# A change to a kernel

A Trainium2 kernel in raw Bass for eight cores. Each change is traced through the code before it is run; then its result is given, and at the end why.

## The inputs

From the reference program:

~~~python
D_MODEL = 1024
BATCH = 4
SEQ = 4096
DEPTH = 1
CTX_LEN = 256
GRID_W = 64
HG_HEADS = 8
HG_HEAD_DIM = 128
HG_WIDTH = HG_HEADS * HG_HEAD_DIM
CONV_WIDTH = 1024
CONV_K = 3
MIX_WIDTH = HG_WIDTH + CONV_WIDTH
HG_COLS = 5 * HG_WIDTH
CONV_COLS = 4 * CONV_WIDTH
IN_COLS = HG_COLS + CONV_COLS
CHUNK = 64
EPS = 1e-6
def setup_inputs(seed: int = 0) -> dict:
    key = jax.random.key(seed)
    ks = jax.random.split(key, 13)
    f32 = jnp.float32
    x = jax.random.normal(ks[0], (BATCH, SEQ, D_MODEL), f32)
    c = jax.random.normal(ks[1], (BATCH, D_MODEL), f32)
    ctx = jax.random.normal(ks[2], (BATCH, CTX_LEN, D_MODEL), f32)
    c_ctx = jax.random.normal(ks[3], (D_MODEL,), f32)
    norm_w = 1.0 + 0.02 * jax.random.normal(ks[4], (DEPTH, D_MODEL), f32)
    w_ada = 0.5 * D_MODEL ** -0.5 * jax.random.normal(ks[5], (DEPTH, D_MODEL, 3 * D_MODEL), f32)
    b_ada = 0.02 * jax.random.normal(ks[6], (DEPTH, 3 * D_MODEL), f32)
    w_in = D_MODEL ** -0.5 * jax.random.normal(ks[7], (DEPTH, D_MODEL, IN_COLS), f32)
    hg_lb_logits = 0.1 * jax.random.normal(ks[8], (2, DEPTH + 1, HG_WIDTH), f32)
    hg_onorm_w = 1.0 + 0.02 * jax.random.normal(ks[9], (DEPTH, HG_HEAD_DIM), f32)
    conv_w = CONV_K ** -0.5 * jax.random.normal(ks[10], (DEPTH, CONV_K, CONV_WIDTH), f32)
    w_out = MIX_WIDTH ** -0.5 * jax.random.normal(ks[11], (DEPTH, MIX_WIDTH, D_MODEL), f32)
    final_norm_w = 1.0 + 0.02 * jax.random.normal(ks[12], (D_MODEL,), f32)
    return {'x': x, 'c': c, 'ctx': ctx, 'c_ctx': c_ctx, 'norm_w': norm_w, 'w_ada': w_ada,
            'b_ada': b_ada, 'w_in': w_in, 'hg_lb_logits': hg_lb_logits, 'hg_onorm_w': hg_onorm_w,
            'conv_w': conv_w, 'w_out': w_out, 'final_norm_w': final_norm_w}
~~~

## The kernel

This version passes the check below. Parts that the changes do not touch are left out, as marked.

~~~python
import numpy as np
from contextlib import ExitStack
import concourse.bass as bass
import concourse.mybir as mybir
from concourse.bass_utils import run_bass_kernel_spmd
F32 = mybir.dt.float32
BF16 = mybir.dt.bfloat16
AF = mybir.ActivationFunctionType
ALU = mybir.AluOpType
EPS = 1e-6
class Cfg:
    def __init__(self, D=1024, NH=8, NCC=8, T_OWN=2048, T_PRE=2048, T_CTX=256, GRID_W=64):
        self.D, self.NH, self.NCC = D, NH, NCC
# ... lines 14 to 19 left out
def build(cfg):
    D, NH, NCC, KD, NM = cfg.D, cfg.NH, cfg.NCC, cfg.KD, cfg.NM
    T_OWN, T_PRE, T_CTX = cfg.T_OWN, cfg.T_PRE, cfg.T_CTX
    HALF, NHALF = cfg.HALF, cfg.NHALF
    NBO, NBP = T_OWN // 512, T_PRE // 512
    NCO, NCP, NCX = T_OWN // 128, T_PRE // 128, T_CTX // 128
# ... lines 26 to 40 left out
    wout_d = dt("w_out", [128, NM * D])
    fw_d = dt("fw_bc", [128, D])
    out_d = dt("out", [T_OWN, D], "ExternalOutput")
    pe, act, dve, pool, sp = nc.tensor, nc.scalar, nc.vector, nc.gpsimd, nc.sync
    with ExitStack() as es:
        names = """d_lbl d_misc d_fw d_c d_wada0 d_wada1 d_gb d_x0 d_x1 d_x2 d_x3 d_x4 d_x5 d_x6 d_x7
            d_wp0 d_wp1 d_wh0 d_wh1 d_wc0 d_wc1 d_wo0 d_wo1 d_wo2 d_wo3 d_xr0 d_xr1 d_xr2 d_out0 d_out1 d_out2
            g_const g_ones g_lf v_lb a_lb a_c v_c p_ada v_mod v_gate a_sq0 a_ln a_rstd v_xs p_xT a_ev v_ev
            p_z a_sg p_v v_v a_lf v_sc v_e1 a_e1 a_eb v_kh p_kT v_kt p_P v_S
# ... lines 50 to 62 stand in the diff
        modsb = sb(es, "modsb", [128, 2 * KD, 2]); gvec = sb(es, "gvec", [128, KD, 2])
        lbl = sb(es, "lbl", [128, 2, 2, NH]); lbd = sb(es, "lbd", [128, 2, NH])
        oml = sb(es, "oml", [128, 2, NH]); noml = sb(es, "noml", [128, 2, NH])
        onw = sb(es, "onw", [128, 1]); convw = sb(es, "convw", [128, 3, NCC])
        normw = sb(es, "normw", [128, KD]); badafm = sb(es, "badafm", [128, 2 * KD])
        ones_b = sb(es, "ones_b", [128, 128], BF16)
        pb = [es.enter_context(nc.psum_tensor(f"pb{i}", [128, 512], F32)) for i in range(8)]
# ... lines 70 to 84 left out
        for (xd, hT, TT, which, tbase) in segs:
# ... lines 86 to 95 left out
        def consts_pool(e):
            n = 0
            def step(inst):
                return inst.then_inc(S["g_const"], 1)
            step(e.memset(ident_f[:], 0.0))
            e.wait_ge(S["g_const"], 1)
            step(e.affine_select(out=ident_f[:], in_=ident_f[:], pattern=[[-1, 128]], compare_op=ALU.not_equal,
                                 fill=1.0, base=0, channel_multiplier=1))
            e.wait_ge(S["g_const"], 2)
            step(e.tensor_copy(out=ident_b[:], in_=ident_f[:]))
            step(e.memset(maskA, 1.0))
            step(e.memset(maskB, 1.0))
            step(e.memset(scanmask[:], 1.0))
            step(e.memset(ones_b[:], 1.0))
            e.wait_ge(S["g_const"], 7)
            step(e.affine_select(out=maskA, in_=maskA, pattern=[[1, 128]], compare_op=ALU.is_ge,
# ... lines 112 to 118 stand in the diff
            e.dma_start(out=convw[:].rearrange("p a b -> p (a b)"), in_=convw_d[:, :]).then_inc(S["d_misc"], 16)
            e.dma_start(out=normw[:], in_=normw_d[:, :]).then_inc(S["d_misc"], 16)
            e.dma_start(out=badafm[:], in_=badafm_d[:, :]).then_inc(S["d_misc"], 16)
# ... lines 122 to 132 left out
        def stageA_pe(e):
            e.wait_ge(S["v_c"], 2)
            for kind in range(2):
                e.wait_ge(S[f"d_wada{kind}"], 16)
                for jo in range(KD):
                    col = (kind * KD + jo) * 2
                    for ji in range(KD):
                        mm = e.matmul(pb[6][:, col:col + 2], lhsT=wada_sb[kind][:, ji, jo * 128:(jo + 1) * 128],
                                      rhs=sc2[:, ji, :], start=(ji == 0), stop=(ji == KD - 1))
                mm.then_inc(S["p_ada"], 1)
            e.wait_ge(S["d_wada0"], 32)
            for hf in range(NHALF):
                for ji in range(KD):
                    mm = e.matmul(pb[4 + hf][:, 0:HALF], lhsT=screp[:, ji, :], rhs=wada_sb[0][:, ji, hf * HALF:(hf + 1) * HALF],
# ... lines 147 to 159 left out
        def stageA_act(e):
# ... lines 161 to 165 left out
            for gi, (xd, hT, which, xi0, t0, G) in enumerate(xgroups):
# ... lines 167 to 175 left out
                for j in range(0, KD, 2):
                    e.wait_ge(S["p_xT"], gi * KD + j + 1)
                    e.activation(out=hT_slice(hT, j, t0, G), in_=pb[0][:, 0:G * 128], func=AF.Identity,
                                 scale=gvec[:, j, which:which + 1], bias=modsb[:, j, which:which + 1]).then_inc(S["a_ev"], 1)
# ... lines 180 to 233 left out
        for hd in range(NH):
# ... lines 235 to 243 left out
        def stageB_pe(e):
            after_stageA(e)
            def state_part(gi, grp):
# ... lines 247 to 253 left out
                for bi, (hd, wg, hT, tok0, n, form, ld, si, vbuf, vt0, first, nv) in enumerate(grp):
# ... lines 255 to 260 left out
                    for i in range(nch):
                        mm = e.matmul(pb[5 + bi][:, 0:128], lhsT=ktokb[jj % 4][:, i, :], rhs=vbuf[:, vt0 + i, :],
                                      start=(i == 0), stop=(i == nch - 1))
                    mm.then_inc(S["p_P"], 1)
            for gi, grp in enumerate(all_groups):
                for bi, (hd, wg, hT, tok0, n, form, ld, si, vbuf, vt0, first, nv) in enumerate(grp):
# ... lines 267 to 271 left out
                    for j in range(KD):
                        mm = e.matmul(pb[jj % 4][:, 0:n], lhsT=wp[hd % 2][:, wg, j, :], rhs=hT[:, j, tok0:tok0 + n],
                                      start=(j == 0), stop=(j == KD - 1))
                    mm.then_inc(S["p_z"], 1)
                    if nv is not None:
                        if hd * NVJ + nv > 0:
                            e.wait_ge(S["v_v"], hd * NVJ + nv)
                        for i in range(n // 128):
                            for j in range(KD):
                                mm = e.matmul(pb[4][:, i * 128:(i + 1) * 128], lhsT=hT[:, j, tok0 + i * 128:tok0 + (i + 1) * 128],
# ... lines 282 to 286 left out
        def stageB_act(e):
            after_stageA(e)
            for gi, grp in enumerate(all_groups):
# ... lines 290 to 295 left out
                for bi, (hd, wg, hT, tok0, n, form, ld, si, vbuf, vt0, first, nv) in enumerate(grp):
# ... lines 297 to 300 left out
                    e.activation(out=lft[jj % 4][:, 1:n + 1], in_=sgt[jj % 4][:, 0:n], func=AF.Ln,
                                 scale=noml[:, ld, hd:hd + 1], bias=1.0).then_inc(S["a_lf"], 1)
# ... lines 303 to 313 left out
        def stageB_dve(e):
# ... lines 315 to 334 left out
            for gi, grp in enumerate(all_groups):
# ... lines 336 to 362 left out
                for bi, (hd, wg, hT, tok0, n, form, ld, si, vbuf, vt0, first, nv) in enumerate(grp):
# ... lines 364 to 367 left out
                    e.scalar_tensor_tensor(out=khat[jj % 4][:, 0:n], in0=sgt[jj % 4][:, 0:n], scalar=oml[:, ld, hd:hd + 1],
                                           in1=bbt[jj % 4][:, 0:n], op0=ALU.mult, op1=ALU.mult).then_inc(S["v_kh"], 1)
# ... lines 370 to 392 left out
        U1 = NH * NBO
        ymixT = sb(es, "ymixT", [128, NM, T_OWN], BF16)
        wh = [sb(es, f"wh{i}", [128, 5 * KD * 128], BF16) for i in range(2)]
        wc = [sb(es, f"wc{i}", [128, 4 * KD * 128], BF16) for i in range(2)]
# ... lines 397 to 410 stand in the diff
        vh = sb(es, "vh", [128, NCO, 128], BF16)
        SpF = sb(es, "SpF", [128, NCO, 128], BF16); SpG = sb(es, "SpG", [128, 4, 128], BF16)
        kt = sb(es, "kt", [128, 8, 128], BF16)
        UF = sb(es, "UF", [128, 2, 128]); UG = sb(es, "UG", [128, 2, 128])
        am = sb(es, "am", [128, 2, 2, 2, 128], BF16)
        sq = sb(es, "sq", [128, 512], BF16)
        rs = sb(es, "rs", [128, 512])
        PRJ = pb[0:4]
        KT = pb[4][:, :].bitcast(BF16)
# ... lines 420 to 425 stand in the diff
            return 3 - t % 4 if (t // 4) % 2 else t % 4
        def dF(hd):
            return 0 if hd % 2 else 1
# ... lines 429 to 433 left out
        for s in range(NS):
            n, m, t = s, s - 1, s - 4
            kinds = []
            if s < NE:
                P1, CV = n < U1, 0 <= m < U1
# ... lines 439 to 450 left out
        def bank_of(kind, i):
            return PRJ[ring_at[(kind, i)] % 4]
# ... lines 453 to 458 left out
        wog = [wh[0][:, 0:4 * D]] + [hT_own[:, b, :, :].rearrange("p j t -> p (j t)") for b in range(3)]
        wo4 = [w.rearrange("p (m d) -> p m d", m=4) for w in wog]
        hT3 = hT_own[:, 3, :, :].rearrange("p j t -> p (j t)")
# ... lines 462 to 468 stand in the diff
        tiles = [4 * blk2(U1 - 4 + j) + i for j in range(4) for i in range(4)]
        MORD = list(range(NH - 1)) + list(range(NH, NM)) + [NH - 1]
        def stageC_pe(e):
            after_stageB(e)
            def proj(kind, i, w, b):
                bank = take_bank(e, kind, i)
                for j in range(KD):
                    mm = e.matmul(bank[:, :], lhsT=w[:, j, :], rhs=hT_own[:, b, j, :], start=(j == 0), stop=(j == KD - 1))
                mm.then_inc(S["p_" + kind], 1)
            def keysT(s, n, t):
                if s > 1:
                    e.wait_ge(S["a_kt"], s - 1)
                if t >= 0:
                    e.wait_ge(S["v_k"], 2 * unit_of(t) + 2)
                    for x in range(4):
                        c = 4 * blk2(t) + x
                        tr = e.transpose(out=KT[:, x * 128:(x + 1) * 128], in_=kh[:, 1 - dF(t // 4), c * 128:(c + 1) * 128], identity=ident_b[:])
                if n < U1:
                    e.wait_ge(S["v_k"], 2 * n + 1)
                    for x in range(4):
# ... lines 489 to 512 stand in the diff
                if 2 * t + p > 0:
                    e.wait_ge(S["v_m"], 2 * t + p)
                for x in range(2):
                    c = 4 * blk2(t) + 2 * p + x
                    for d in range(2):
                        mm = e.matmul(AT[:, (2 * x + d) * 128:(2 * x + d + 1) * 128], lhsT=kh[:, d, c * 128:(c + 1) * 128],
                                      rhs=qh[:, d, c * 128:(c + 1) * 128], start=True, stop=True)
                mm.then_inc(S["p_AT"], 1)
            def heads_out(t):
                hd, dG = t // 4, 1 - dF(t // 4)
                e.wait_ge(S["v_m"], 2 * t + 2)
                e.wait_ge(S["g_SF"], 4 * (unit_of(t) + 1))
                if t > 0:
                    e.wait_ge(S["v_fin"], t)
                for k, c in enumerate(order(dG, blk2(t))):
                    x = c % 4
                    o = OO[:, x * 128:(x + 1) * 128]
                    cs = slice(c * 128, (c + 1) * 128)
                    e.matmul(o, lhsT=vh[:, c, :], rhs=am[:, x // 2, x % 2, 0, :], start=True, stop=False)
                    e.matmul(o, lhsT=vh[:, c, :], rhs=am[:, x // 2, x % 2, 1, :], start=False, stop=False)
                    e.matmul(o, lhsT=SpF[:, c, :], rhs=qh[:, 1 - dG, cs], start=False, stop=False)
                    e.wait_ge(S["g_SG"], 4 * t + k + 1)
                    mm = e.matmul(o, lhsT=SpG[:, k, :], rhs=qh[:, dG, cs], start=False, stop=True)
                mm.then_inc(S["p_o"], 1)
            def sumsq(t):
                bank = take_bank(e, "one", t)
                e.wait_ge(S["a_sq"], t + 1)
                e.matmul(bank[:, :], lhsT=ones_b[:], rhs=sq[:], start=True, stop=True).then_inc(S["p_one"], 1)
            for s in range(NE):
                n, m, t = s, s - 1, s - 4
                P1, CV = n < U1, 0 <= m < U1
                if P1:
                    hd, b, w = n // 4, blk1(n), wh4[(n // 4) % 2]
                    if n % 4 == 0:
                        e.wait_ge(S[f"d_wh{hd % 2}"], 16 * (hd // 2 + 1))
                if CV:
                    cc, bm, wv = m // 4, blk1(m), wc4[(m // 4) % 2]
# ... lines 550 to 552 left out
                if P1:
                    proj("g", n, w[:, 3], b)
                if n >= 1:
# ... lines 556 to 568 stand in the diff
                    scores(t, 1)
                if CV:
                    proj("h", m, wv[:, 0], bm)
                if P1:
                    bank = take_bank(e, "v", n)
                    for x in range(4):
                        for j in range(KD):
                            mm = e.matmul(bank[:, x * 128:(x + 1) * 128], lhsT=hT_own[:, b, j, x * 128:(x + 1) * 128],
                                          rhs=w[:, 4, j, :], start=(j == 0), stop=(j == KD - 1))
                    mm.then_inc(S["p_v2"], 1)
# ... lines 579 to 586 left out
            for s in range(NE, NS):
                j, t = s - NE, s - 4
                P2 = t < U1
                for x in range(8):
                    q = 8 * j + x
                    i, hf = tiles[q // 2], q % 2
                    bank = take_bank(e, "out", q)
                    for k, mi in enumerate(MORD):
                        if q == 0 and mi % 4 == 0:
                            e.wait_ge(S[f"d_wo{mi // 4}"], 16)
                        if q == 0 and mi == NM - 1:
                            e.wait_ge(S["g_yc"], U1)
                        if x == 0 and mi == NH - 1:
                            e.wait_ge(S["g_y"], U1 - 3 + j)
                        mm = e.matmul(bank[:, :], lhsT=ymixT[:, mi, i * 128:(i + 1) * 128], rhs=wo4[mi // 4][:, mi % 4, hf * HALF:(hf + 1) * HALF],
                                      start=(k == 0), stop=(k == NM - 1))
                    mm.then_inc(S["p_out"], 1)
# ... lines 604 to 611 stand in the diff
                        heads_out(t)
                    if P2 and x == 4:
                        sumsq(t)
        def stageC_act(e):
            after_stageB(e)
            def keys_copy(s, n, t):
                e.wait_ge(S["p_kT2"], s)
                if n > 0 and s > 1:
                    e.wait_ge(S["p_PF"], min(n, U1))
                if t > 0:
                    e.wait_ge(S["p_PG"], t)
                lo, hi = (0 if t >= 0 else 4), (8 if n < U1 else 4)
                e.activation(out=kt[:, lo:hi, :], in_=KT[:, lo * 128:hi * 128].rearrange("p (a b) -> p a b", b=128), func=AF.Copy).then_inc(S["a_kt"], 1)
            def squares(t):
                e.wait_ge(S["p_o"], t + 1)
                if t > 0:
                    e.wait_ge(S["p_one"], t)
                e.activation(out=sq[:], in_=OO[:, :], func=AF.Square).then_inc(S["a_sq"], 1)
            def rstd_heads(t):
                e.wait_ge(S["p_one"], t + 1)
                if t > 0:
                    e.wait_ge(S["g_y"], t)
                e.activation(out=rs[:], in_=bank_of("one", t)[:, :], func=AF.Ln, scale=1.0 / 128, bias=EPS).then_inc(S["a_rl"], 1)
                e.wait_ge(S["a_rl"], t + 1)
                e.activation(out=rs[:], in_=rs[:], func=AF.Exp, scale=-0.5).then_inc(S["a_rs"], 1)
            for s in range(NE):
                n, m, t = s, s - 1, s - 4
                P1, CV = n < U1, 0 <= m < U1
                hd, b = n // 4, blk1(n)
                if CV:
                    e.wait_ge(S["p_gt"], m + 1)
                    if m >= 2:
                        e.wait_ge(S["g_yc"], m - 1)
                    e.activation(out=cgt[m % 2][:], in_=bank_of("gt", m)[:, :], func=AF.Sigmoid).then_inc(S["a_sgt"], 1)
                if P1:
                    e.wait_ge(S["p_g"], n + 1)
                    if n > 0:
                        e.wait_ge(S["v_sil"], n)
                    e.activation(out=sgg[:], in_=bank_of("g", n)[:, :], func=AF.Sigmoid).then_inc(S["a_sgg"], 1)
                if n >= 1:
                    keys_copy(s, n - 1, t)
                if P1:
                    e.wait_ge(S["p_z0"], n + 1)
                    if n > 0:
                        e.wait_ge(S["v_k"], 2 * n)
                    e.activation(out=sg[:, 0, :], in_=bank_of("z0", n)[:, :], func=AF.Sigmoid, scale=-1.0).then_inc(S["a_s0"], 1)
                    e.wait_ge(S["p_z1"], n + 1)
                    e.activation(out=sg[:, 1, :], in_=bank_of("z1", n)[:, :], func=AF.Sigmoid, scale=-1.0).then_inc(S["a_s1"], 1)
                    if n > 0:
# ... lines 661 to 670 stand in the diff
                if CV:
                    e.wait_ge(S["p_h"], m + 1)
# ... lines 673 to 678 stand in the diff
                    e.wait_ge(S["p_v2"], n + 1)
                    if t >= 0:
                        e.wait_ge(S["p_o"], t + 1)
                    e.activation(out=vh[:, 4 * b:4 * b + 4, :], in_=bank_of("v", n)[:, :].rearrange("p (a b) -> p a b", b=128),
                                 func=AF.Copy).then_inc(S["a_v"], 1)
                    e.wait_ge(S["v_sF"], n + 1)
                    if n >= 2:
                        e.wait_ge(S["v_UF"], 4 * (n - 1))
                        e.wait_ge(S["g_SF"], 4 * (n - 1))
                    e.activation(out=rF[n % 2][:], in_=sF[n % 2][:], func=AF.Exp).then_inc(S["a_rF"], 1)
                    if n % 4 == 3:
                        e.wait_ge(S["v_sG"], hd + 1)
                        if hd >= 2:
# ... lines 692 to 707 stand in the diff
                i, k = tiles[p], p % 3
                e.wait_ge(S["g_yx"], p + 1)
                if p == 0:
                    e.wait_ge(S["p_bg"], U1)
                e.activation(out=junk3, in_=yt[k], func=AF.Square, accum_out=fs[:, 0, p:p + 1]).then_inc(S["a_fsq"], 1)
                e.wait_ge(S["a_fsq"], p + 1)
                e.activation(out=fs[:, 1, p:p + 1], in_=fs[:, 0, p:p + 1], func=AF.Ln, scale=1.0 / D, bias=EPS).then_inc(S["a_fln"], 1)
                e.wait_ge(S["a_fln"], p + 1)
                e.activation(out=fs[:, 2, p:p + 1], in_=fs[:, 1, p:p + 1], func=AF.Exp, scale=-0.5).then_inc(S["a_frs"], 1)
# ... lines 717 to 730 left out
        def stageC_dve(e):
            after_stageB(e)
            e.wait_ge(S["g_const"], 9)
            e.wait_ge(S["g_bb"], 3)
            u3 = u[:].rearrange("p (r t) -> p r t", t=GW)
            a3 = acc[:].rearrange("p (r t) -> p r t", t=GW)
            def states_F(n):
# ... lines 738 to 740 left out
                for k, c in enumerate(order(dF(hd), blk1(n))):
                    v = 4 * n + k
                    cur = Sst[:, 2 * hd + dF(hd), :] if v % 16 == 0 else UF[:, (v - 1) % 2, :]
                    if v >= 2:
                        e.wait_ge(S["g_SF"], v)
                    if v > 0:
                        e.wait_ge(S["v_UF"], v)
                    e.scalar_tensor_tensor(out=UF[:, v % 2, :], in0=cur, scalar=rF[n % 2][:, c % 4:c % 4 + 1],
                                           in1=PP[:, (c % 4) * 128:(c % 4 + 1) * 128], op0=ALU.mult, op1=ALU.add).then_inc(S["v_UF"], 1)
            def states_G(t):
                hd = t // 4
                e.wait_ge(S["p_PG"], t + 1)
                e.wait_ge(S["a_rG"], hd + 1)
                for k, c in enumerate(order(1 - dF(hd), blk2(t))):
                    v = 4 * t + k
                    cur = Sst[:, 2 * hd + 1 - dF(hd), :] if v % 16 == 0 else UG[:, (v - 1) % 2, :]
                    if v >= 2:
                        e.wait_ge(S["g_SG"], v)
                    if v > 0:
                        e.wait_ge(S["v_UG"], v)
                    e.scalar_tensor_tensor(out=UG[:, v % 2, :], in0=cur, scalar=rG[hd % 2][:, c:c + 1],
                                           in1=PP[:, (c % 4) * 128:(c % 4 + 1) * 128], op0=ALU.mult, op1=ALU.add).then_inc(S["v_UG"], 1)
            def mask_scores(t, p):
                e.wait_ge(S["p_AT"], 2 * t + p + 1)
                if t > 0:
                    e.wait_ge(S["p_o"], t)
                e.tensor_tensor(out=am[:, p].rearrange("p x d c -> p x (d c)"), in0=AT[:, :].rearrange("p (x y) -> p x y", x=2),
                                in1=mask2[:].rearrange("p (o a) b -> p o (a b)", o=1).to_broadcast([128, 2, 256]),
                                op=ALU.mult).then_inc(S["v_m"], 1)
            def finish(t):
                e.wait_ge(S["a_rs"], t + 1)
# ... lines 772 to 805 stand in the diff
                    e.wait_ge(S["a_sgt"], m + 1)
                    e.tensor_tensor(out=cgt[m % 2][:], in0=bank_of("gt", m)[:, :], in1=cgt[m % 2][:], op=ALU.mult).then_inc(S["v_t2"], 1)
                if P1:
                    e.wait_ge(S["a_sgg"], n + 1)
# ... lines 810 to 850 stand in the diff
                if hf == 0 and p >= 3:
                    e.wait_ge(S["v_ot"], p - 2)
                e.tensor_tensor(out=yt[p % 3][:, hf * HALF:(hf + 1) * HALF], in0=bank_of("out", q)[:, 0:HALF],
                                in1=gate_bc[:, hf * HALF:(hf + 1) * HALF], op=ALU.mult).then_inc(S["v_yt"], 1)
            def scaled(p):
                if p == 0:
                    e.wait_ge(S["d_fw"], 16)
                if p < 3:
                    e.wait_ge(S["p_bg"], U1)
# ... lines 860 to 862 left out
                e.scalar_tensor_tensor(out=ot[p % 3], in0=yt[p % 3], scalar=fs[:, 2, p:p + 1], in1=fw_bc,
                                       op0=ALU.mult, op1=ALU.mult).then_inc(S["v_ot"], 1)
# ... lines 865 to 867 left out
            e.wait_ge(S["p_v2"], U1)
            e.wait_ge(S["g_q"], 2 * U1)
            for s in range(NE, NS):
                j, t = s - NE, s - 4
                P2 = t < U1
                gated(4 * j, 0)
                if j > 0:
# ... lines 875 to 882 stand in the diff
                scaled(4 * j)
                gated(4 * j + 1, 1)
# ... lines 885 to 892 left out
            scaled(NCO - 1)
        def stageC_pool(e):
# ... lines 895 to 899 left out
            def load_wo(g):
                e.dma_start(out=wog[g], in_=wout_d[:, 4 * g * D:4 * (g + 1) * D], max_dma_last_dim=4096).then_inc(S[f"d_wo{g}"], 16)
# ... lines 902 to 908 stand in the diff
            def states_F(n):
                hd = n // 4
# ... lines 911 to 913 left out
                for k, c in enumerate(order(dF(hd), blk1(n))):
                    v = 4 * n + k
                    cur = Sst[:, 2 * hd + dF(hd), :] if v % 16 == 0 else UF[:, (v - 1) % 2, :]
                    if v % 16 != 0:
                        e.wait_ge(S["v_UF"], v)
                    e.tensor_scalar(out=SpF[:, c, :], in0=cur, scalar1=rF[n % 2][:, c % 4:c % 4 + 1], scalar2=0.0,
                                    op0=ALU.mult, op1=ALU.add).then_inc(S["g_SF"], 1)
            def states_G(t):
                hd = t // 4
                e.wait_ge(S["a_rG"], hd + 1)
                if t > 0:
                    e.wait_ge(S["p_o"], t)
                for k, c in enumerate(order(1 - dF(hd), blk2(t))):
                    v = 4 * t + k
                    cur = Sst[:, 2 * hd + 1 - dF(hd), :] if v % 16 == 0 else UG[:, (v - 1) % 2, :]
                    if v % 16 != 0:
                        e.wait_ge(S["v_UG"], v)
                    e.tensor_scalar(out=SpG[:, k, :], in0=cur, scalar1=rG[hd % 2][:, c:c + 1], scalar2=0.0,
                                    op0=ALU.mult, op1=ALU.add).then_inc(S["g_SG"], 1)
            def gate_out(t):
                hd, tk = t // 4, slice(blk2(t) * 512, (blk2(t) + 1) * 512)
                e.wait_ge(S["v_fin"], t + 1)
                e.tensor_tensor(out=ymixT[:, hd, tk], in0=rs[:], in1=ymixT[:, hd, tk], op=ALU.mult).then_inc(S["g_y"], 1)
            def conv_out(m):
                tk = slice(blk1(m) * 512, (blk1(m) + 1) * 512)
                e.wait_ge(S["v_t3"], m + 1)
# ... lines 940 to 955 stand in the diff
                hd, b = n // 4, blk1(n)
                if n % 4 == 1 and n >= 5 and hd + 1 < NH:
                    e.wait_ge(S["p_v2"], 4 * hd)
                    load_wh(hd + 1)
                if s % 4 == 2 and s >= 6 and (s - 2) // 4 + 1 < NCC:
                    e.wait_ge(S["p_bg"], 4 * ((s - 2) // 4))
                    load_wc((s - 2) // 4 + 1)
                if s == U1 - 3:
                    e.wait_ge(S["p_v2"], U1 - 4)
                    load_wo(0)
                if s >= U1 - 2:
# ... lines 967 to 995 stand in the diff
                e.tensor_tensor(out=yt[p % 3], in0=yt[p % 3], in1=xr[p % 3], op=ALU.add).then_inc(S["g_yx"], 1)
            conv_out(U1 - 1)
            gate_out(NE - 5)
            for s in range(NE, NS):
                j, t = s - NE, s - 4
                P2 = t < U1
# ... lines 1002 to 1011 left out
        def stageC_sp(e):
            after_stageB(e)
            e.wait_ge(S["v_k"], 2 * U1)
            e.dma_start(out=fw_bc, in_=fw_d[:, :]).then_inc(S["d_fw"], 16)
            def load_x(p):
                i = tiles[p]
                if p >= 3:
                    e.wait_ge(S["g_yx"], p - 2)
                elif p < 2:
                    e.wait_ge(S["p_bg"], U1 - 4)
# ... lines 1022 to 1040 left out
def host_prep(cfg, inp, b, s, HGW, CW):
    D, NH, NCC, KD, NM = cfg.D, cfg.NH, cfg.NCC, cfg.KD, cfg.NM
# ... lines 1043 to 1079 left out
    for hd in range(NH):
        h0 = hd * 128
        wpre[hd, :, 0], wpre[hd, :, 1], wpre[hd, :, 2] = grp(o_zA + h0), grp(o_zB + h0), grp(o_i + h0)
        for gi, off in enumerate([o_q, o_zA, o_zB, o_g, o_i]):
# ... lines 1084 to 1117 left out
~~~

## The check

Each version is built for the chip and then run in the instruction-level simulator with its race detector on. The run must end, and the outputs must be finite and agree with the reference within bounds. A version can fail by a data race, a semaphore race, a deadlock, NaN or inf, wrong values, a read of memory that it has not written, or a refusal by the build. The simulator fills memory that was never written with NaN and refuses most reads of bytes that still belong to an earlier tile.

## Change 1, to the kernel above

~~~diff
--- before.py
+++ after.py
@@ -50,13 +50,13 @@
             p_gt p_g p_z0 p_z1 p_q p_h p_v2 p_cg p_one p_bg p_kT2 p_PF p_PG p_AT p_o p_out
             a_sgt a_sgg a_kt a_s0 a_s1 a_ln2 a_q a_hs a_sq a_v a_rF a_rG a_ep a_en a_rl a_rs a_fsq a_fln a_frs
             v_k v_c1 v_c2 v_t2 v_t3 v_sil v_fin v_UF v_UG v_m v_sc2 v_mr v_sF v_sG v_u v_yt v_ot
-            g_bb g_q g_yc g_SF g_SG g_y g_sub g_acc g_yx""".split()
+            g_bb g_q g_yc g_SF g_SG g_y g_pad g_acc g_yx""".split()
         S = {n: es.enter_context(nc.semaphore(n)) for n in names}
         sb = lambda st, n, s, d=F32: st.enter_context(nc.sbuf_tensor("s_" + n, s, d))
         ident_f = sb(es, "ident_f", [128, 128]); ident_b = sb(es, "ident_b", [128, 128], BF16)
         mask2 = sb(es, "mask2", [128, 2, 128])
         maskA = mask2[:, 0, :]; maskB = mask2[:, 1, :]
-        scanmask = sb(es, "scanmask", [128, 516])
+        scanmask = sb(es, "scanmask", [128, 260])
         hT_own = sb(es, "hT_own", [128, NBO, KD, 512], BF16)
         Sst = sb(es, "Sst", [128, 2 * NH, 128])
         gate_bc = sb(es, "gate_bc", [128, D])
@@ -112,7 +112,7 @@
                                  fill=0.0, base=0, channel_multiplier=-1))
             step(e.affine_select(out=maskB, in_=maskB, pattern=[[-1, 128]], compare_op=ALU.is_ge,
                                  fill=0.0, base=0, channel_multiplier=1))
-            step(e.memset(scanmask[:].rearrange("p (c t) -> p c t", t=129)[:, :, 0:1], 0.0))
+            step(e.memset(scanmask[:].rearrange("p (c t) -> p c t", t=65)[:, :, 0:1], 0.0))
         def stageA_sp(e):
             e.dma_start(out=lbl[:].rearrange("p a b c -> p (a b c)"), in_=lbl_d[:, :]).then_inc(S["d_lbl"], 16)
             e.dma_start(out=onw[:], in_=onw_d[:, :]).then_inc(S["d_misc"], 16)
@@ -397,14 +397,13 @@
         wh4 = [t[:].rearrange("p (g j c) -> p g j c", g=5, j=KD) for t in wh]
         wc4 = [t[:].rearrange("p (g j c) -> p g j c", g=4, j=KD) for t in wc]
         sg = sb(es, "sg", [128, 2, 512])
-        BB = sb(es, "BB", [128, 2, 4, 129])
+        BB = sb(es, "BB", [128, 2, 524])
         EP = sb(es, "EP", [128, 2, 512])
-        EN = BB[:].rearrange("p a b c -> p (a b c)")[:, 0:1024].rearrange("p (a b) -> p a b", a=2)
         qf = sb(es, "qf", [128, 512])
         sgg = sb(es, "sgg", [128, 512])
         u = sb(es, "u", [128, 512]); acc = sb(es, "acc", [128, 512])
         cgt = [sb(es, f"cgt{i}", [128, 512]) for i in range(2)]
-        mid = sb(es, "mid", [128, 2, NCO + 2]); rest = sb(es, "rest", [128, 2, NCO + 2])
+        nmid = sb(es, "nmid", [128, 2, NCO + 2]); rest = sb(es, "rest", [128, 2, NCO + 2])
         sF = [sb(es, f"sF{i}", [128, 4]) for i in range(2)]; rF = [sb(es, f"rF{i}", [128, 4]) for i in range(2)]
         sG = sb(es, "sG", [128, NCO]); rG = [sb(es, f"rG{i}", [128, NCO]) for i in range(2)]
         kh = sb(es, "kh", [128, 2, T_OWN], BF16); qh = sb(es, "qh", [128, 2, T_OWN], BF16)
@@ -420,6 +419,16 @@
         PP, AT, OO = pb[5], pb[6], pb[7]
         NS = U1 + 5
         NE = U1 + 1
+        HB = 261
+        def lf_view(k):
+            return BB[:, k, 0:2 * HB + 2].rearrange("p (h s) -> p h s", s=HB + 1)[:, :, 0:260].rearrange("p h (c t) -> p h c t", t=65)[:, :, :, 0:64]
+        def b_view(k, d):
+            return BB[:, k, 1 - d:1 - d + 2 * HB].rearrange("p (h s) -> p h s", s=HB)[:, :, 0:260].rearrange("p h (c t) -> p h c t", t=65)[:, :, :, 0:64]
+        def b_col(k, base):
+            return BB[:, k, base:base + 260].rearrange("p (c t) -> p c t", t=65)[:, :, 0] if base + 260 <= 524 else \
+                BB[:, k, base - 64:base + 196].rearrange("p (c t) -> p c t", t=65)[:, :, 64]
+        def by_half(ap):
+            return ap.rearrange("p (c h t) -> p h c t", h=2, t=64)
         def blk1(n):
             return n % 4 if (n // 4) % 2 else 3 - n % 4
         def blk2(t):
@@ -462,7 +471,7 @@
         yt = [wh[1][:, 0:2 * D].bitcast(F32), wh[1][:, 2 * D:4 * D].bitcast(F32), hT3[:, 0:2 * D].bitcast(F32)]
         junk3 = hT3[:, 2 * D:4 * D].bitcast(F32)
         xr = [wc[0][:, 0:2 * D].bitcast(F32), wc[0][:, 2 * D:4 * D].bitcast(F32),
-              BB[:].rearrange("p a b c -> p (a b c)")[:, 0:D]]
+              BB[:].rearrange("p a b -> p (a b)")[:, 0:D]]
         ot = [wc[1][:, 0:2 * D].bitcast(F32), wc[1][:, 2 * D:4 * D].bitcast(F32), EP[:].rearrange("p a b -> p (a b)")]
         fw_bc = sg[:].rearrange("p a b -> p (a b)")
         fs = sb(es, "fs", [128, 3, NCO])
@@ -489,24 +498,22 @@
                         c = 4 * blk1(n) + x
                         tr = e.transpose(out=KT[:, (4 + x) * 128:(5 + x) * 128], in_=kh[:, dF(n // 4), c * 128:(c + 1) * 128], identity=ident_b[:])
                 tr.then_inc(S["p_kT2"], 1)
+            def outer_G(n, t):
+                e.wait_ge(S["a_kt"], t + 4)
+                e.wait_ge(S["v_UF"], min(4 * n, 4 * U1))
+                for x in range(4):
+                    mm = e.matmul(PP[:, x * 128:(x + 1) * 128], lhsT=kt[:, x, :], rhs=vh[:, 4 * blk2(t) + x, :], start=True, stop=True)
+                mm.then_inc(S["p_PG"], 1)
             def outer_F(n, t):
                 e.wait_ge(S["a_kt"], n + 1)
                 e.wait_ge(S["a_v"], n + 1)
-                if t > 0:
-                    e.wait_ge(S["v_UG"], 4 * t)
+                if t >= 0:
+                    e.wait_ge(S["v_UG"], 4 * t + 4)
                 if n > 0:
                     e.wait_ge(S["v_UF"], 4 * n)
                 for x in range(4):
                     mm = e.matmul(PP[:, x * 128:(x + 1) * 128], lhsT=kt[:, 4 + x, :], rhs=vh[:, 4 * blk1(n) + x, :], start=True, stop=True)
                 mm.then_inc(S["p_PF"], 1)
-            def outer_G(n, t):
-                e.wait_ge(S["a_kt"], t + 4)
-                e.wait_ge(S["v_UF"], min(4 * (n + 1), 4 * U1))
-                if t > 0:
-                    e.wait_ge(S["v_UG"], 4 * t)
-                for x in range(4):
-                    mm = e.matmul(PP[:, x * 128:(x + 1) * 128], lhsT=kt[:, x, :], rhs=vh[:, 4 * blk2(t) + x, :], start=True, stop=True)
-                mm.then_inc(S["p_PG"], 1)
             def scores(t, p):
                 e.wait_ge(S["v_k"], 2 * unit_of(t) + 2)
                 e.wait_ge(S["g_q"], 2 * unit_of(t) + 2)
@@ -556,13 +563,14 @@
                     keysT(s, n - 1, t)
                 if P1:
                     proj("z0", n, w[:, 1 + dF(hd)], b)
-                if n >= 1:
-                    outer_F(n - 1, t)
+                if t >= 0:
+                    outer_G(n - 1, t)
                 if P1:
                     proj("z1", n, w[:, 2 - dF(hd)], b)
                 if t >= 0:
                     scores(t, 0)
-                    outer_G(n - 1, t)
+                if n >= 1:
+                    outer_F(n - 1, t)
                 if P1:
                     proj("q", n, w[:, 0], b)
                 if t >= 0:
@@ -604,8 +612,8 @@
                     if P2 and x == 0:
                         keysT(s, U1, t)
                     if P2 and x == 1:
+                        outer_G(U1, t)
                         scores(t, 0)
-                        outer_G(U1, t)
                     if P2 and x == 2:
                         scores(t, 1)
                     if P2 and x == 3:
@@ -661,10 +669,12 @@
                         e.wait_ge(S["g_q"], 2 * n)
                     else:
                         e.wait_ge(S["g_bb"], 3)
+                    if n > 0:
+                        e.wait_ge(S["g_pad"], 2 * n)
                     for k in range(2):
                         d = dF(hd) if k == 0 else 1 - dF(hd)
                         e.wait_ge(S[f"a_s{k}"], n + 1)
-                        e.activation(out=BB[:, k, :, 1:129], in_=sg[:, k, :].rearrange("p (c t) -> p c t", t=128), func=AF.Ln,
+                        e.activation(out=lf_view(k), in_=by_half(sg[:, k, :]), func=AF.Ln,
                                      scale=noml[:, d, hd:hd + 1], bias=1.0).then_inc(S["a_ln2"], 1)
                     e.wait_ge(S["p_q"], n + 1)
                     e.activation(out=qf[:], in_=bank_of("q", n)[:, :], func=AF.Copy).then_inc(S["a_q"], 1)
@@ -673,6 +683,14 @@
                     if m > 0:
                         e.wait_ge(S["v_c2"], m)
                     e.activation(out=u[:], in_=bank_of("h", m)[:, :], func=AF.Copy).then_inc(S["a_hs"], 1)
+                if P1:
+                    for k in range(2):
+                        d = dF(hd) if k == 0 else 1 - dF(hd)
+                        e.wait_ge(S["v_sc2"], 4 * n + 2 * k + 2)
+                        e.activation(out=by_half(EP[:, k, :]), in_=b_view(k, d), func=AF.Exp).then_inc(S["a_ep"], 1)
+                        e.wait_ge(S["v_mr"], 4 * n + 2 * k + 2)
+                        e.wait_ge(S["a_ep"], 2 * n + k + 1)
+                        e.activation(out=b_view(k, d), in_=b_view(k, d), func=AF.Exp, scale=-1.0).then_inc(S["a_en"], 1)
                 if t >= 0:
                     squares(t)
                 if P1:
@@ -692,16 +710,6 @@
                             e.wait_ge(S["v_UG"], 16 * (hd - 1))
                             e.wait_ge(S["g_SG"], 16 * (hd - 1))
                         e.activation(out=rG[hd % 2][:], in_=sG[:], func=AF.Exp).then_inc(S["a_rG"], 1)
-                    e.wait_ge(S["g_sub"], 2 * n + 2)
-                    for k in range(2):
-                        off = 1 if (dF(hd) if k == 0 else 1 - dF(hd)) == 0 else 0
-                        e.activation(out=EP[:, k, :].rearrange("p (c t) -> p c t", t=128), in_=BB[:, k, :, off:off + 128],
-                                     func=AF.Exp).then_inc(S["a_ep"], 1)
-                    e.wait_ge(S["a_ep"], 2 * n + 2)
-                    for k in range(2):
-                        off = 1 if (dF(hd) if k == 0 else 1 - dF(hd)) == 0 else 0
-                        e.activation(out=BB[:, k, :, off:off + 128], in_=BB[:, k, :, off:off + 128],
-                                     func=AF.Exp, scale=-1.0).then_inc(S["a_en"], 1)
                 if t >= 0:
                     rstd_heads(t)
             def rstd_rows(p):
@@ -772,34 +780,30 @@
                 e.scalar_tensor_tensor(out=rs[:], in0=OO[:, :], scalar=onw[:, 0:1], in1=rs[:], op0=ALU.mult, op1=ALU.mult).then_inc(S["v_fin"], 1)
             def keys(n):
                 hd = n // 4
-                e.wait_ge(S["a_en"], 2 * n + 2)
                 if n >= 4:
                     e.wait_ge(S["p_AT"], 2 * (n - 4) + 2)
                     e.wait_ge(S["p_kT2"], n)
                 for k in range(2):
                     d = dF(hd) if k == 0 else 1 - dF(hd)
-                    off = 1 - d
-                    dec = EP[:, k, :].rearrange("p (c t) -> p c t", t=128) if d == 1 else BB[:, k, :, off:off + 128]
-                    e.scalar_tensor_tensor(out=kh[:, d, blk1(n) * 512:(blk1(n) + 1) * 512].rearrange("p (c t) -> p c t", t=128),
-                                           in0=sg[:, k, :].rearrange("p (c t) -> p c t", t=128), scalar=oml[:, d, hd:hd + 1],
-                                           in1=dec, op0=ALU.mult, op1=ALU.mult).then_inc(S["v_k"], 1)
+                    e.wait_ge(S["a_en"], 2 * n + k + 1)
+                    e.scalar_tensor_tensor(out=by_half(kh[:, d, blk1(n) * 512:(blk1(n) + 1) * 512]), in0=by_half(sg[:, k, :]),
+                                           scalar=oml[:, d, hd:hd + 1], in1=by_half(EP[:, k, :]) if d == 1 else b_view(k, d),
+                                           op0=ALU.mult, op1=ALU.mult).then_inc(S["v_k"], 1)
             def taps(m):
                 cc = m // 4
+                e.wait_ge(S["p_bg"], m + 1)
+                e.wait_ge(S["v_t2"], m + 1)
+                e.tensor_tensor(out=cgt[m % 2][:], in0=bank_of("bg", m)[:, :], in1=cgt[m % 2][:], op=ALU.mult).then_inc(S["v_t3"], 1)
                 e.wait_ge(S["g_acc"], m + 1)
                 e.scalar_tensor_tensor(out=a3[:, :, 1:GW], in0=u3[:, :, 0:GW - 1], scalar=convw[:, 0, cc:cc + 1], in1=a3[:, :, 1:GW],
                                        op0=ALU.mult, op1=ALU.add).then_inc(S["v_c1"], 1)
                 e.wait_ge(S["v_c1"], m + 1)
                 e.scalar_tensor_tensor(out=a3[:, :, 0:GW - 1], in0=u3[:, :, 1:GW], scalar=convw[:, 2, cc:cc + 1], in1=a3[:, :, 0:GW - 1],
                                        op0=ALU.mult, op1=ALU.add).then_inc(S["v_c2"], 1)
-                e.wait_ge(S["p_bg"], m + 1)
-                e.wait_ge(S["v_t2"], m + 1)
-                e.tensor_tensor(out=cgt[m % 2][:], in0=bank_of("bg", m)[:, :], in1=cgt[m % 2][:], op=ALU.mult).then_inc(S["v_t3"], 1)
             for s in range(NE):
                 n, m, t = s, s - 1, s - 4
                 P1, CV = n < U1, 0 <= m < U1
                 hd, b = n // 4, blk1(n)
-                if n >= 1:
-                    keys(n - 1)
                 if m >= 1:
                     taps(m - 1)
                 if CV:
@@ -810,41 +814,44 @@
                     e.tensor_tensor(out=ymixT[:, hd, b * 512:(b + 1) * 512], in0=bank_of("g", n)[:, :], in1=sgg[:], op=ALU.mult).then_inc(S["v_sil"], 1)
                 if t >= 1:
                     finish(t - 1)
+                if t >= 0:
+                    states_G(t)
+                    mask_scores(t, 0)
                 if n >= 1:
                     states_F(n - 1)
                 if t >= 0:
-                    mask_scores(t, 0)
-                    states_G(t)
                     mask_scores(t, 1)
                 if P1:
                     for k in range(2):
                         e.wait_ge(S["a_ln2"], 2 * n + k + 1)
-                        X = BB[:, k].rearrange("p c t -> p (c t)")
-                        e.tensor_tensor_scan(out=X, data0=X, data1=scanmask[:, :], initial=0.0, op0=ALU.add, op1=ALU.mult).then_inc(S["v_sc2"], 1)
-                        e.wait_ge(S["v_sc2"], 2 * n + k + 1)
-                        e.tensor_copy(out=mid[:, k, 1 + 4 * b:5 + 4 * b], in_=BB[:, k, :, 64]).then_inc(S["v_mr"], 1)
-                        e.tensor_tensor(out=rest[:, k, 1 + 4 * b:5 + 4 * b], in0=BB[:, k, :, 128], in1=BB[:, k, :, 64],
-                                        op=ALU.subtract).then_inc(S["v_mr"], 1)
+                        X0, X1 = BB[:, k, 0:260][:, ::-1], BB[:, k, HB:HB + 260]
+                        e.tensor_tensor_scan(out=X0, data0=scanmask[:, :], data1=X0, initial=0.0, op0=ALU.mult, op1=ALU.subtract).then_inc(S["v_sc2"], 1)
+                        e.tensor_tensor_scan(out=X1, data0=scanmask[:, :], data1=X1, initial=0.0, op0=ALU.mult, op1=ALU.add).then_inc(S["v_sc2"], 1)
+                        e.wait_ge(S["v_sc2"], 4 * n + 2 * k + 2)
+                        e.tensor_copy(out=nmid[:, k, 1 + 4 * b:5 + 4 * b], in_=b_col(k, 0)).then_inc(S["v_mr"], 1)
+                        e.tensor_copy(out=rest[:, k, 1 + 4 * b:5 + 4 * b], in_=b_col(k, HB + 64)).then_inc(S["v_mr"], 1)
                     e.wait_ge(S["v_mr"], 4 * n + 4)
                     if n >= 2:
                         e.wait_ge(S["a_rF"], n - 1)
                     if dF(hd) == 0:
-                        e.tensor_tensor(out=sF[n % 2][:], in0=mid[:, 0, 1 + 4 * b:5 + 4 * b], in1=rest[:, 0, 4 * b:4 * b + 4],
-                                        op=ALU.add).then_inc(S["v_sF"], 1)
+                        e.tensor_tensor(out=sF[n % 2][:], in0=rest[:, 0, 4 * b:4 * b + 4], in1=nmid[:, 0, 1 + 4 * b:5 + 4 * b],
+                                        op=ALU.subtract).then_inc(S["v_sF"], 1)
                     else:
-                        e.tensor_tensor(out=sF[n % 2][:], in0=rest[:, 0, 1 + 4 * b:5 + 4 * b], in1=mid[:, 0, 2 + 4 * b:6 + 4 * b],
-                                        op=ALU.add).then_inc(S["v_sF"], 1)
+                        e.tensor_tensor(out=sF[n % 2][:], in0=rest[:, 0, 1 + 4 * b:5 + 4 * b], in1=nmid[:, 0, 2 + 4 * b:6 + 4 * b],
+                                        op=ALU.subtract).then_inc(S["v_sF"], 1)
                     if n % 4 == 3:
                         if hd > 0:
                             e.wait_ge(S["a_rG"], hd)
                         if dF(hd) == 1:
-                            e.tensor_tensor(out=sG[:], in0=mid[:, 1, 1:NCO + 1], in1=rest[:, 1, 0:NCO], op=ALU.add).then_inc(S["v_sG"], 1)
+                            e.tensor_tensor(out=sG[:], in0=rest[:, 1, 0:NCO], in1=nmid[:, 1, 1:NCO + 1], op=ALU.subtract).then_inc(S["v_sG"], 1)
                         else:
-                            e.tensor_tensor(out=sG[:], in0=rest[:, 1, 1:NCO + 1], in1=mid[:, 1, 2:NCO + 2], op=ALU.add).then_inc(S["v_sG"], 1)
+                            e.tensor_tensor(out=sG[:], in0=rest[:, 1, 1:NCO + 1], in1=nmid[:, 1, 2:NCO + 2], op=ALU.subtract).then_inc(S["v_sG"], 1)
                 if CV:
                     e.wait_ge(S["p_cg"], m + 1)
                     e.wait_ge(S["a_hs"], m + 1)
                     e.tensor_tensor(out=u[:], in0=bank_of("cg", m)[:, :], in1=u[:], op=ALU.mult).then_inc(S["v_u"], 1)
+                if P1:
+                    keys(n)
             def gated(p, hf):
                 q = 2 * p + hf
                 e.wait_ge(S["p_out"], q + 1)
@@ -875,8 +882,8 @@
                     scaled(4 * j - 1)
                 gated(4 * j, 1)
                 if P2:
+                    states_G(t)
                     mask_scores(t, 0)
-                    states_G(t)
                 gated(4 * j + 1, 0)
                 if P2:
                     mask_scores(t, 1)
@@ -902,7 +909,7 @@
             load_wh(0)
             load_wc(0)
             e.memset(BB[:], 0.0).then_inc(S["g_bb"], 1)
-            e.memset(mid[:], 0.0).then_inc(S["g_bb"], 1)
+            e.memset(nmid[:], 0.0).then_inc(S["g_bb"], 1)
             e.memset(rest[:], 0.0).then_inc(S["g_bb"], 1)
             load_wh(1)
             load_wc(1)
@@ -940,16 +947,17 @@
                 e.tensor_tensor(out=ymixT[:, NH + m // 4, tk], in0=acc[:], in1=cgt[m % 2][:], op=ALU.mult).then_inc(S["g_yc"], 1)
             def queries(n):
                 hd, b = n // 4, blk1(n)
-                e.wait_ge(S["a_en"], 2 * n + 2)
+                e.wait_ge(S["v_k"], 2 * n + 2)
                 e.wait_ge(S["a_q"], n + 1)
                 if n >= 4:
                     e.wait_ge(S["p_o"], n - 3)
                 for k in range(2):
                     d = dF(hd) if k == 0 else 1 - dF(hd)
-                    off = 1 - d
-                    dec = EP[:, k, :].rearrange("p (c t) -> p c t", t=128) if d == 0 else BB[:, k, :, off:off + 128]
-                    e.tensor_tensor(out=qh[:, d, b * 512:(b + 1) * 512].rearrange("p (c t) -> p c t", t=128),
-                                    in0=qf[:].rearrange("p (c t) -> p c t", t=128), in1=dec, op=ALU.mult).then_inc(S["g_q"], 1)
+                    e.tensor_tensor(out=by_half(qh[:, d, b * 512:(b + 1) * 512]), in0=by_half(qf[:]),
+                                    in1=by_half(EP[:, k, :]) if d == 0 else b_view(k, d), op=ALU.mult).then_inc(S["g_q"], 1)
+                e.wait_ge(S["g_q"], 2 * n + 2)
+                e.memset(BB[:, :, 0:260].rearrange("p k (c t) -> p k c t", t=65)[:, :, :, 64], 0.0).then_inc(S["g_pad"], 1)
+                e.memset(BB[:, :, HB:HB + 260].rearrange("p k (c t) -> p k c t", t=65)[:, :, :, 0], 0.0).then_inc(S["g_pad"], 1)
             for s in range(NE):
                 n, m, t = s, s - 1, s - 4
                 P1, CV = n < U1, 0 <= m < U1
@@ -967,29 +975,22 @@
                     e.wait_ge(S["p_bg"], s - 1)
                     e.wait_ge(S["p_v2"], s - 1)
                     load_wo(s - U1 + 3)
-                if n >= 1:
-                    queries(n - 1)
                 if m >= 1:
                     conv_out(m - 1)
+                if t >= 0:
+                    states_G(t)
+                if t >= 1:
+                    gate_out(t - 1)
                 if n >= 1:
                     states_F(n - 1)
-                if t >= 1:
-                    gate_out(t - 1)
-                if t >= 0:
-                    states_G(t)
-                if P1:
-                    for k in range(2):
-                        off = 1 if (dF(hd) if k == 0 else 1 - dF(hd)) == 0 else 0
-                        e.wait_ge(S["v_mr"], 4 * n + 2 * k + 2)
-                        e.tensor_tensor(out=BB[:, k, :, off:off + 128], in0=BB[:, k, :, off:off + 128],
-                                        in1=mid[:, k, 1 + 4 * b:5 + 4 * b].rearrange("p (c o) -> p c o", o=1).to_broadcast([128, 4, 128]),
-                                        op=ALU.subtract).then_inc(S["g_sub"], 1)
                 if CV:
                     e.wait_ge(S["v_u"], m + 1)
                     if m > 0:
                         e.wait_ge(S["g_yc"], m)
                     e.tensor_scalar(out=acc[:], in0=u[:], scalar1=convw[:, 1, m // 4:m // 4 + 1], scalar2=0.0,
                                     op0=ALU.mult, op1=ALU.add).then_inc(S["g_acc"], 1)
+                if P1:
+                    queries(n)
             def residual(p):
                 e.wait_ge(S["v_yt"], 2 * p + 2)
                 e.wait_ge(S[f"d_xr{p % 3}"], 16 * (p // 3 + 1))
~~~

### Trace

1. Hunks in order.
 - Names: `g_sub` becomes `g_pad`; `scanmask` 516 -> 260 columns.
 - Pool consts: zeros of `scanmask` at period 65.
 - Buffers: `BB` becomes [128,2,524], `EN` goes, `mid` becomes `nmid`.
 - Helpers `HB`, `lf_view`, `b_view`, `b_col`, `by_half`; `xr[2]` re-rearranged over `BB`.
 - PE: `outer_G` and `outer_F` swap places and change waits on `v_UF`, `v_UG` (bank `PP`); tail order likewise.
 - ACT: wait on `g_pad`; Ln into `lf_view`; the Exp pair moves up, with waits on `v_sc2`, `v_mr`, `a_ep`.
 - DVE: `keys` per k, called for `n` in the same step; `taps` reordered (`v_t3` before `v_c1`, `v_c2`); `states_G` moved up; two scans per k; `sF`, `sG` by subtraction.
 - Pool: `nmid` memset; `queries` waits on `v_k`, then clears pads; step order changed; the `g_sub` block removed.

2. Layout of `BB`. `lf_view` splits 524 into two runs of 262, so half 0 lies at 65c+0..63 and half 1 at 262+65c+0..63, the last column being 262+195+63 = 520. Half 0 pads are 64, 129, 194, 259; half 1 pads are 261, 326, 391, 456. X1 is 261..520. All lie inside 524. `b_view`'s slice ends before column 1-d+522 = 523 at most, also inside.

3. Scans. The old call gave (x + state) * mask, so the form is (data0 op0 state) op1 data1. The new one gives mask*state - x on the reversed half 0. Scan index 0, 65, 130, 195 is column 259, 194, 129, 64: the pads. Position t then holds minus the sum of lf from t to 63. For d = 0, token t reads t+1, which is the prefix relative to the midpoint; for d = 1 it reads t. Half 1 is the ordinary prefix with its pad first. The values are right if the pads hold zero.

4. Are the pads zero at the scan? At n = 0, `e.memset(BB[:], 0.0)` and `g_bb` 3 supply it. The in-place Exp writes 1 into pad 64 (d = 0) or pad 261 (d = 1). `queries` clears both sets with `g_pad` += 2 per unit, and ACT waits for `g_pad` 2n before its Ln; the scan waits for `a_ln2`. Closed.

5. `b_col(k, 0)` gives columns 0, 65, ...: minus the half-0 sum, hence `nmid`. `b_col(k, 325)`: 325+260 = 585 > 524, so the other branch gives 261+64+65c: the half-1 sum. `rest - nmid` equals the old `mid + rest`. Both buffers are zeroed under `g_bb`.

6. Does the in-place Exp overwrite a column still to be copied? ACT waits for `v_mr` 4n+2k+2, after both copies of that k. `v_sc2` now rises by 4 per unit, and its users wait for 4n+2k+2. EP of the previous unit: `keys` is covered by `v_k` 2n, `queries` by `g_q` 2n, both waited earlier on ACT. Closed.

7. Deadlock at the first trips. s = 0: ACT Ln -> DVE scans and copies -> ACT Exp pair -> `keys(0)` -> Pool `queries(0)`. s = 1: `keysT` needs `v_k` 1, present; `keys_copy` raises `a_kt` to 1; `outer_F(0)` needs `a_kt` 1 and `a_v` 1; `states_F(0)` follows on DVE and Pool. A middle trip, s = 10, t = 6: `outer_G(9,6)` needs `a_kt` 10 and `v_UF` 36, which `states_F(8)` at s = 9 gave; `outer_F` needs `v_UG` 28, which `states_G(6)` gives ahead of it. No cycle appears.

8. Tail of `PP`: `outer_G(U1,t)` no longer waits on `v_UG` 4t. At s = NE the preceding `outer_F` waited for exactly that. Later, `heads_out(t-1)` on PE waited for `v_m` 2t, whose DVE instruction follows `states_G(t-1)`; the Trainium skill's VectorE page says that the next op starts only after the pipe empties, apart from ops that are not held. This rests on DVE order and is not a plain failure.

9. Who orders the accumulator `acc`? `taps` now begins `e.tensor_tensor(out=cgt[m % 2][:], ...).then_inc(S["v_t3"], 1)`, and only afterwards come the two `scalar_tensor_tensor` writes to `a3` with `v_c1` and `v_c2`. The consumer on Pool is `conv_out(m)`: its printed body is `tk = ...`, `e.wait_ge(S["v_t3"], m + 1)`, and then, as the first line of the hunk at 940, `e.tensor_tensor(out=ymixT[...], in0=acc[:], in1=cgt[m % 2][:], ...)`. No line stands between line 939 and that read. Before the change `v_t3` was the last of the three, so it covered the taps.

10. Is there another edge? Trip s = 2, m = 1: DVE runs `taps(0)`; Pool reaches `conv_out(0)` first in its compute order. Its earlier waits at s = 1 include `v_UF` up to 3, `v_u` 1 and `v_k` 4. DVE issues all of those at s = 1, before `taps(0)`. Nothing waits for `v_c2` 1. So once `v_t3` is 1, Pool reads `acc` while DVE may be writing columns 1..GW-1 and then 0..GW-2 of each row. The Trainium skill's overview says that the engines run in parallel and are ordered only through semaphores. The wait `g_acc` orders the earlier Pool write before the taps, not the taps before the Pool read. The same pair recurs at every m.

11. Remaining places. `xr[2]` lies over `BB`, and the last unit's pad memsets follow `g_q` 2*U1; the wait of `load_x(2)` is in lines left out, so nothing is concluded. Any use of `scanmask` beyond 260 columns in stage B is also left out. `g_pad` has one incrementing engine; no wait on `g_sub` remains.

12. Weighing. The scan algebra, pads and waits hold, and the first steps do not block. The read of `acc` against the two tap writes is unordered on every schedule, first at s = 2, and the race detector should meet it before any comparison of values. Forecast: a data race on `acc` between VectorE and GpSimd.

Verdict before the run: it fails with a data race (chance of passing: 4 in 100).

### Result

The version was refused by the build.

~~~text
AssertionError: scalar_tensor_tensor: in0 lowers to [[1024, 128], [64, 2], [128, 4], [1, 64]], which has 3 free dimensions of more than one element; the compiler back end takes at most two besides the partition dimension (contiguous dimensions merge: slice or rearrange the operand so that they do, or issue one scalar_tensor_tensor per outer index) (the compiler back end: "ScalarTensorTensor instruction requires 2D or 3D inputs")
  line 1114, in kernel: _NC_CACHE["nc"] = build(cfg)
  line 1040, in build: stageA_dve(dve); stageB_dve(dve); stageC_dve(dve)
  line 854, in stageC_dve: keys(n)
  line 789, in keys: e.scalar_tensor_tensor(out=by_half(kh[:, d, blk1(n) * 512:(blk1(n) + 1) * 512]), in0=by_half(sg[:, k, :]),
~~~

## Trying a fix

The build refuses the first `scalar_tensor_tensor` in `keys(n)`: `in0`, `by_half(sg[:, k, :])`, has free counts 2, 4 and 64 with steps 64, 128 and 1. They cannot merge in h, c, t order, and only two free dimensions are allowed. Change 1 put `by_half` there. One instruction per half leaves `[4, 64]`; only the second increments, so `v_k` still gains one per k. Step 9 of the trace holds too: `v_t3` now precedes both tap writes, so `conv_out` needs `v_c2`. Step 11's overlap of `xr[2]` and `BB` also matters: `load_x(2)` likely waits for `g_q`, while the last pad memsets follow `g_q` `2 * U1`. No later Ln needs them, so the last unit can skip them.

~~~diff
--- before.py
+++ after.py
@@ -787,7 +787,10 @@
                     d = dF(hd) if k == 0 else 1 - dF(hd)
                     e.wait_ge(S["a_en"], 2 * n + k + 1)
-                    e.scalar_tensor_tensor(out=by_half(kh[:, d, blk1(n) * 512:(blk1(n) + 1) * 512]), in0=by_half(sg[:, k, :]),
-                                           scalar=oml[:, d, hd:hd + 1], in1=by_half(EP[:, k, :]) if d == 1 else b_view(k, d),
-                                           op0=ALU.mult, op1=ALU.mult).then_inc(S["v_k"], 1)
+                    dec = by_half(EP[:, k, :]) if d == 1 else b_view(k, d)
+                    for h in range(2):
+                        st = e.scalar_tensor_tensor(out=by_half(kh[:, d, blk1(n) * 512:(blk1(n) + 1) * 512])[:, h, :, :],
+                                                    in0=by_half(sg[:, k, :])[:, h, :, :], scalar=oml[:, d, hd:hd + 1],
+                                                    in1=dec[:, h, :, :], op0=ALU.mult, op1=ALU.mult)
+                    st.then_inc(S["v_k"], 1)
             def taps(m):
                 cc = m // 4
@@ -945,4 +948,5 @@
                 tk = slice(blk1(m) * 512, (blk1(m) + 1) * 512)
                 e.wait_ge(S["v_t3"], m + 1)
+                e.wait_ge(S["v_c2"], m + 1)
                 e.tensor_tensor(out=ymixT[:, NH + m // 4, tk], in0=acc[:], in1=cgt[m % 2][:], op=ALU.mult).then_inc(S["g_yc"], 1)
             def queries(n):
@@ -956,7 +960,8 @@
                     e.tensor_tensor(out=by_half(qh[:, d, b * 512:(b + 1) * 512]), in0=by_half(qf[:]),
                                     in1=by_half(EP[:, k, :]) if d == 0 else b_view(k, d), op=ALU.mult).then_inc(S["g_q"], 1)
-                e.wait_ge(S["g_q"], 2 * n + 2)
-                e.memset(BB[:, :, 0:260].rearrange("p k (c t) -> p k c t", t=65)[:, :, :, 64], 0.0).then_inc(S["g_pad"], 1)
-                e.memset(BB[:, :, HB:HB + 260].rearrange("p k (c t) -> p k c t", t=65)[:, :, :, 0], 0.0).then_inc(S["g_pad"], 1)
+                if n < U1 - 1:
+                    e.wait_ge(S["g_q"], 2 * n + 2)
+                    e.memset(BB[:, :, 0:260].rearrange("p k (c t) -> p k c t", t=65)[:, :, :, 64], 0.0).then_inc(S["g_pad"], 1)
+                    e.memset(BB[:, :, HB:HB + 260].rearrange("p k (c t) -> p k c t", t=65)[:, :, :, 0], 0.0).then_inc(S["g_pad"], 1)
             for s in range(NE):
                 n, m, t = s, s - 1, s - 4
~~~

Each half has two free dimensions, and `v_k` keeps its totals. The new `v_c2` wait cannot block: `taps(m)` needs only `g_acc` m+1, which Pool gives before `conv_out(m)`. The largest wait on `g_pad` is `2 * (U1 - 1)`, still reached. The risk is a second refusal, at the `tensor_tensor` in `queries`, which keeps three free dimensions, or a race behind the new step order in left-out lines. The printed order of waits looks sound, so a pass is more likely. Chance of passing: 71 in 100.

The patched version passed the check.

The run confirms that splitting `keys` by half meets the build's rule and that the whole patch passes the check; it was not run on a chip. The patch cures the fault and keeps the change. The `v_c2` wait and skipped pad memsets were not tested alone; the latter guesses at the wait of `load_x(2)`, which is in lines left out. The forecast's "`taps(m)` needs only `g_acc` m+1" is false: it also waits for `p_bg` and `v_t2`, both m+1. Both waits stand before `v_t3` is raised, and `conv_out(m)` waited for `v_t3` already, so they add no new way to block.

## Why change 1 failed

The rule comes from the message: `scalar_tensor_tensor` takes at most two free dimensions that do not merge. Before the change, `keys` split its operands only as c and t with t=128, so even the padded `BB` view had two free dimensions. The output and both tensor inputs took three with `by_half` or `b_view`, so `in0` is only the one named. `queries` kept such views in `tensor_tensor` and the patched version passed, so the build does not hold `tensor_tensor` to this limit.

For `acc` the rule is that a semaphore does not cover the writes that its engine issues after its increment. Before the change `v_t3` was raised after both taps.

On a chip. The build refuses this version, so no program exists and nothing reaches a chip.

The trace in hindsight. Steps 2 to 7 checked the addresses and order of the new views, but no step checked whether `by_half` and `b_view` are legal operands of `e.scalar_tensor_tensor`. Steps 6 and 7 treat `keys` only as a link in the semaphore chain. The limit on dimensions is learnt from the message.

Steps 9 and 10 point to a second fault that no run showed: the refusal came before any race could be reported, and the patched version already has the wait for `v_c2`. Step 12 ranked it first, though a refusal by the build comes before any race. In step 10 the sentence that nothing waits for `v_c2` 1 is false as written: at s = 2 ACT waits for it before it rewrites `u`. The step's list of Pool's waits at s = 1 also leaves out `a_q` 2, which ACT raises before that wait. No printed wait on Pool before `conv_out(0)` depends on that, so the finding about `acc` stands in the code. Step 8 quotes the gap between DVE instructions; what carries the order there is that `v_m` 2t is raised by an instruction issued on DVE after `states_G(t-1)`.

To carry over. When a change gives a `scalar_tensor_tensor` a reordered view in place of a flat or two-level one, write out the step and count pairs of the output and both tensor inputs after merging, and check that each has at most two free dimensions of more than one element, before tracing semaphores.
